# A change to a kernel

A Trainium2 kernel in Tile for eight cores. Each change is traced through the code before it is run; then its result is given, and at the end why.

## The inputs

From the reference program:

~~~python
D_MODEL = 1024
BATCH = 1
SEQ = 1024
DEPTH = 1
N_META = 16
HEAD_DIM = 64
CONV_WIDTH = D_MODEL // 4
CONV_HEADS = CONV_WIDTH // HEAD_DIM
CONV_K = 3
POOL_WIDTH = D_MODEL // 4
POOL_WINDOWS = (2, 4, 8, 16)
N_POOL_GROUPS = len(POOL_WINDOWS)
PG = POOL_WIDTH // N_POOL_GROUPS
ATTN_WIDTH = D_MODEL // 2
ATTN_HEADS = ATTN_WIDTH // HEAD_DIM
MIX_WIDTH = CONV_WIDTH + POOL_WIDTH + ATTN_WIDTH
IN_WIDTH = 3 * CONV_WIDTH + POOL_WIDTH + 3 * ATTN_WIDTH
D_FF = 4 * D_MODEL
Q_BLOCK = 128
EPS = 1e-6
SPLITS = (CONV_WIDTH, 2 * CONV_WIDTH, 3 * CONV_WIDTH,
          3 * CONV_WIDTH + POOL_WIDTH,
          3 * CONV_WIDTH + POOL_WIDTH + ATTN_WIDTH,
          3 * CONV_WIDTH + POOL_WIDTH + 2 * ATTN_WIDTH)
kernel_name = "hybrid_conv_pool_stickbreak_trunk"
_drawn_inputs = setup_float32
def setup_float32(seed: int = 0) -> dict:
    key = jax.random.key(0)
    ks = jax.random.split(key, 12)
    f32 = jnp.float32
    nrm = lambda k, s: jax.random.normal(k, s, f32)
    return {
        "x": nrm(ks[0], (BATCH, SEQ, D_MODEL)),
        "meta_tokens": nrm(ks[1], (N_META, D_MODEL)),
        "g_mix": 1.0 + 0.02 * nrm(ks[2], (DEPTH, D_MODEL)),
        "w_in": nrm(ks[3], (DEPTH, D_MODEL, IN_WIDTH)) * D_MODEL ** -0.5,
        "w_conv": nrm(ks[4], (DEPTH, CONV_K, CONV_WIDTH)) * CONV_K ** -0.5,
        "w_pool": nrm(ks[5], (DEPTH, N_POOL_GROUPS, PG, PG)) * PG ** -0.5,
        "pool_scale": 1.0 + 0.02 * nrm(ks[6], (DEPTH, POOL_WIDTH)),
        "w_out": nrm(ks[7], (DEPTH, MIX_WIDTH, D_MODEL)) * MIX_WIDTH ** -0.5,
        "g_mlp": 1.0 + 0.02 * nrm(ks[8], (DEPTH, D_MODEL)),
        "w_up": nrm(ks[9], (DEPTH, D_MODEL, D_FF)) * D_MODEL ** -0.5,
        "w_down": nrm(ks[10], (DEPTH, D_FF, D_MODEL)) * D_FF ** -0.5,
        "g_final": 1.0 + 0.02 * nrm(ks[11], (D_MODEL,)),
    }
def setup_float32(seed=0):
    import zlib
    import numpy as np
    out = dict(_drawn_inputs(seed))
    spreads = {}
    factors = {'meta_tokens': 2.744,
     'g_mix': 2.988,
     'pool_scale': 31.506,
     'g_mlp': 13.403,
     'g_final': 7.973}
    for name, (base, spread) in spreads.items():
        noise = np.random.default_rng([zlib.crc32(name.encode()), seed]).standard_normal(out[name].shape)
        drawn = base * np.exp(spread * noise) if base else spread * noise
        out[name] = __import__('jax').numpy.asarray(drawn.astype(out[name].dtype))
    for name, factor in factors.items():
        out[name] = (out[name] * factor).astype(out[name].dtype)
    return out
def setup_inputs():
    return {k: jnp.asarray(v).astype(jnp.bfloat16) for k, v in setup_float32(0).items()}
~~~

## The kernel

This version passes the check below.

~~~python
from contextlib import ExitStack
import numpy as np
import concourse.bass as bass
from concourse import mybir
from concourse.libnrt import PhysicalAddress, logical_to_physical_core_id
from concourse.masks import make_identity
from concourse.replica_groups import get_dma_mask_from_physical
F32 = mybir.dt.float32
BF = mybir.dt.bfloat16
AF = mybir.ActivationFunctionType
ALU = mybir.AluOpType
ET = mybir.EngineType
EPS = 1e-6
GROUP = [list(range(8))]
def input_shard_spec():
    return {
        "w_up": (None, None, "hbm"),
        "w_down": (None, None, "hbm"),
        "w_out": (None, None, "hbm"),
        "g_mlp": (None, "hbm"),
        "pool_scale": (None, "hbm"),
        "w_conv": (None, None, "hbm"),
        "w_pool": (None, "hbm", None, None),
        "g_final": ("hbm",),
    }
def target(arm, rank):
    logical = arm.logical - arm.logical % 8 + rank
    phys = logical_to_physical_core_id(logical, arm.node_id_4)
    mask = get_dma_mask_from_physical(arm.pa.phys, phys)
    return PhysicalAddress.from_phys(phys, node_id=arm.node_id_4), mask
def pieces_of(m):
    n = -(-(16 + 128 * m) // 512)
    base, extra = divmod(m, n)
    sizes = [base + (1 if j >= n - extra else 0) for j in range(n)]
    cuts, at = [], 0
    for s in sizes:
        cuts.append((at, at + s))
        at += s
    return cuts
def kernel(tc, ins, outs):
    nc = tc.nc
    x, meta, w_in = ins["x"], ins["meta_tokens"], ins["w_in"]
    w_up, w_down, w_out = ins["w_up"], ins["w_down"], ins["w_out"]
    out = outs[0]
    V, S, G, T, Y = nc.vector, nc.scalar, nc.gpsimd, nc.tensor, nc.sync
    pid = Y.partition_id()
    par = Y.snap(pid % 2)
    opar = Y.snap(1 - par)
    pair = Y.snap(pid // 2)
    pid_t = T.partition_id()
    win = T.snap((pid_t // 2) * 1024)
    coef = np.zeros((2, 128, 5), np.float32)
    for p in range(2):
        for half in range(2):
            w = (2, 4, 8, 16)[2 * p + half]
            for c, j in enumerate((0, 1, 2, 4, 8)):
                coef[p, 64 * half : 64 * half + 64, c] = (1.0 / w if j < w else 0.0) - (j == 0)
    coef_d = nc.inline_tensor(coef.reshape(256, 5))
    es = ExitStack()
    sb = es.enter_context(tc.sbuf_pool(name="sb", bufs=1))
    ring2 = es.enter_context(tc.sbuf_pool(name="ring2", bufs=2))
    ring3 = es.enter_context(tc.sbuf_pool(name="ring3", bufs=3))
    xpool = es.enter_context(tc.sbuf_pool(name="xp", bufs=5))
    xT = sb.tile([128, 9, 8, 128], BF, name="xT")
    yr = [sb.tile([128, 8, 64], BF, name=f"yr{t}") for t in range(2)]
    ycp_o = sb.tile([128, 2, 2, 128], BF, name="ycp_o")
    hT_o = [sb.tile([128, 4, 128], BF, name=f"hT_o{t}") for t in range(2)]
    hs_o = sb.tile([128, 2], F32, name="hs_o")
    mT_o = [[sb.tile([128, 8, 128], BF, name=f"mT_o{t}{i}") for i in range(2)] for t in range(2)]
    og = [sb.tile([128, 8, 257], mybir.dt.int32, name=f"og{t}") for t in range(2)]
    with es, tc.collective(
        replica_groups=GROUP,
        shared_outs=[
            xT[:, 5:9], yr[0][:], yr[1][:], ycp_o[:], hT_o[0][:], hT_o[1][:], hs_o[:],
            *[m[:] for mt in mT_o for m in mt], og[0][:], og[1][:],
        ],
        sems=13,
    ) as cc, tc.manual_schedule():
        S_X, S_A2A, S_YCP, S_H, S_HS, S_M, S_G = 0, 1, 3, 4, 6, 7, 11
        def pair_send(dst, src, sem):
            for arm in tc.SwitchCoreId([ET.Pool]):
                pa, mask = target(arm, (arm.logical % 8) ^ 1)
                cc.remote_dma(
                    dst, src, remote_sem=cc.sems[sem], pid=pa.pnc, routing_id=pa.rid, dma_engine_mask=mask
                )
                cc.wait_inc(cc.sems[sem], bin(mask).count("1"), acquire=[dst])
        recent = []
        def load(dst, src, paced=True):
            i = Y.dma_start(out=dst, in_=src)
            if paced and len(recent) >= 3:
                tc.add_manual_dep(
                    i.ins, recent[-3].ins.name,
                    mybir.DependencyInfo(mybir.DependencyClass.Sync, mybir.DependencyReason.DATA),
                    reason="pace",
                )
            recent.append(i)
            return i
        warm = sb.tile([1, 1], F32, name="warm")
        V.memset(warm[:], 0.0)
        xts = []
        def load_x(i):
            t_ = xpool.tile([128, 1024], BF, name="xt")
            load(t_[:], x[0, 128 * i : 128 * i + 128, :], False)
            xts.append(t_)
        load_x(0)
        S.activation(warm[:], warm[:], AF.Sigmoid)
        prow = sb.tile([20, 128], BF, name="prow")
        wblk = sb.tile([128, 128], BF, name="wblk")
        V.memset(wblk[:], 0.0)
        gf = sb.tile([128, 512], BF, name="gf")
        xm = sb.tile([16, 1024], BF, name="xm")
        for dst, src in (
            (prow[0:8, :], ins["g_mix"][0].rearrange("(a b) -> a b", b=128)),
            (prow[8:12, :], ins["g_mlp"][0].rearrange("(a b) -> a b", b=128)),
            (prow[12:13, :], ins["pool_scale"][:, :]),
            (prow[13:16, :], ins["w_conv"][0]),
            (xm[:], meta[:, :]),
        ):
            S.dma_start(out=dst, in_=src)
        ident = sb.tile([128, 128], BF, name="ident")
        make_identity(nc, ident[:])
        xo = sb.tile([128, 2, 512], BF, name="xo")
        xq = x[0].rearrange("(t q p) d -> q p t d", t=2, p=128)
        own = xpool.tile([128, 1024], BF, name="xt")
        load(own[:], xq[bass.ds(pair, 1), :, 1, :].rearrange("o p d -> (o p) d"), False)
        load(
            xo[:, 1, :], xq[bass.ds(pair, 1), :, 1, bass.ds(par * 512, 512)].rearrange("o p d -> (o p) d"), False
        )
        load(prow[16:20, :], ins["g_mix"][0].rearrange("(a b) -> a b", b=128)[bass.ds(par * 4, 4), :], False)
        load_x(1)
        w_ina = w_in[0].rearrange("(a p) n -> p a n", p=128)
        wqkv = sb.tile([128, 8, 192], BF, name="wqkv")
        for c in (1, 0, 2):
            load(wqkv[:, :, 64 * c : 64 * c + 64], w_ina[:, :, bass.ds(pid * 64 + (1024 + 512 * c), 64)], False)
        load_x(2)
        load_x(3)
        wcp = [ring2.tile([128, 4, 512], BF, name="wcp") for _ in range(2)]
        for c in (2, 1, 0, 3):
            for h in range(2):
                load(
                    wcp[h][:, :, 128 * c : 128 * c + 128],
                    w_ina[:, 4 * h : 4 * h + 4, bass.ds(par * 128 + 256 * c, 128)],
                )
        cf = sb.tile([128, 5], F32, name="cf")
        load(cf[:], coef_d[:][bass.ds(par * 128, 128), :])
        for g in range(2):
            load(
                wblk[64 * g : 64 * g + 64, 64 * g : 64 * g + 64], ins["w_pool"][0, g],
            )
        load(xo[:, 0, :], xq[bass.ds(pair, 1), :, 0, bass.ds(par * 512, 512)].rearrange("o p d -> (o p) d"))
        wo = sb.tile([128, 8, 512], BF, name="wo")
        wor = w_out[0]
        for k, row in enumerate((par * 128, par * 128 + 256, opar * 128, opar * 128 + 256)):
            load(wo[:, k, :], wor[bass.ds(row, 128), :])
        for h in range(2):
            load(
                wo[:, 4 + 2 * h : 6 + 2 * h, :],
                wor[512 + 256 * h : 768 + 256 * h, :].rearrange("(a p) n -> p a n", p=128),
            )
        load(gf[:], ins["g_final"][0:512].partition_broadcast(128))
        wu = [sb.tile([128, 8, 512], BF, name=f"wu{i}") for i in range(4)]
        w_upa = w_up[0].rearrange("(a p) n -> p a n", p=128)
        for i in range(4):
            for half, p_ in ((0, par), (1, opar)):
                for q in range(2):
                    load(
                        wu[i][:, 4 * half + 2 * q : 4 * half + 2 * q + 2, :],
                        w_upa[:, bass.ds(p_ * 4 + 2 * q, 2), 512 * i : 512 * i + 512],
                    )
        w_dna = w_down[0].rearrange("(a p) n -> p a n", p=128)
        wd = []
        def load_wd(i, tile_):
            p_ = par if i < 4 else opar
            for q in range(2):
                load(
                    tile_[:, 1024 * q : 1024 * q + 1024].rearrange("p (a n) -> p a n", a=2),
                    w_dna[:, bass.ds(p_ * 16 + (4 * (i % 4) + 2 * q), 2), :],
                )
            wd.append(tile_)
        for i in range(4):
            load_wd(i, sb.tile([128, 2048], BF, name=f"wd{i}"))
        mask = sb.tile([128, 128], BF, name="mask")
        G.memset(mask[:], 0.0)
        G.affine_select(
            out=mask[:], in_=mask[:], pattern=[[-1, 128]], compare_op=ALU.is_gt, fill=-30000.0, base=0,
            channel_multiplier=1,
        )
        mhalf = sb.tile([128, 8], F32, name="mhalf")
        G.memset(mhalf[:], -0.5)
        VV = sb.tile([128, 9, 64], BF, name="VV")
        G.memset(VV[:, 0, :], 0.0)
        NB = 3
        aa = [sb.tile([128, 9 * 128], BF, name=f"aa{i}") for i in range(NB)]
        for a_ in aa:
            G.memset(a_[:, 16:128], 0.0)
        mm = es.enter_context(tc.psum_pool(name="mm", bufs=3))
        pt = es.enter_context(tc.psum_pool(name="pt", bufs=2))
        pz = es.enter_context(tc.psum_pool(name="pz", bufs=2))
        pv = es.enter_context(tc.psum_pool(name="pv", bufs=1))
        ss = sb.tile([128, 6], F32, name="ss")
        rs = sb.tile([128, 6], F32, name="rs")
        srcs = [xm, *xts, own]
        def stat(i):
            n = 16 if i == 0 else 128
            junk = ring2.tile([128, 1024], BF, name="xn")
            S.activation(junk[0:n, :], srcs[i][0:n, :], AF.Square, accum_out=ss[0:n, i : i + 1])
        def rstd(i):
            n = 16 if i == 0 else 128
            G.tensor_scalar(rs[0:n, i : i + 1], ss[0:n, i : i + 1], 1.0 / 1024, EPS, ALU.mult, ALU.add)
            G.tensor_tensor(rs[0:n, i : i + 1], rs[0:n, i : i + 1], mhalf[0:n, 0:1], ALU.pow)
        xgs = sb.tile([128, 4, 128], BF, name="xgs")
        pc = sb.tile([128, 20], F32, name="pc")
        def params():
            pc_p = pt.tile([128, 20], BF, name="tp")
            T.transpose(pc_p[:], prow[:], ident[0:20, 0:20])
            V.tensor_copy(pc[:], pc_p[:])
        def own_tile():
            rstd(5)
            xn = ring2.tile([128, 1024], BF, name="xn")
            V.tensor_scalar(xn[:, 0:512], xo[:, 1, :], rs[:, 5:6], None, ALU.mult)
            tp = pt.tile([128, 8, 128], BF, name="tp")
            for k in range(4):
                T.transpose(tp[:, k, :], xn[:, 128 * k : 128 * k + 128], ident[:])
            for k in range(4):
                V.tensor_scalar(xgs[:, k, :], tp[:, k, :], pc[:, 16 + k : 17 + k], None, ALU.mult)
            inc = cc.remote_dma_broadcast_einops(
                xT[:, 5:9].rearrange("p j (h k) t -> p (j h) (k t)", h=2), xgs[:].rearrange("p k t -> p (k t)"),
                remote_sem=cc.sems[S_X], repeat="R p f -> S p R f",
            )
            cc.wait_inc(cc.sems[S_X], inc, acquire=[xT[:, 5:9]])
        def norm_tile(i):
            n = 16 if i == 0 else 128
            rstd(i)
            xn = ring2.tile([128, 1024], BF, name="xn")
            V.tensor_scalar(xn[0:n, :], srcs[i][0:n, :], rs[0:n, i : i + 1], None, ALU.mult)
            tp = pt.tile([128, 8, 128], BF, name="tp")
            for k in range(8):
                T.transpose(tp[:, k, 0:n], xn[0:n, 128 * k : 128 * k + 128], ident[0:n, 0:n])
            for k in range(8):
                V.tensor_scalar(xT[:, i, k, 128 - n : 128], tp[:, k, 0:n], pc[:, k : k + 1], None, ALU.mult)
        QT = sb.tile([64, 1024], BF, name="QT")
        KT = sb.tile([64, 1040], BF, name="KT")
        def project(t0, nt):
            if t0 == 0:
                kp = mm.tile([128, 512], F32, name="mm")
                for k in range(8):
                    T.matmul(
                        kp[0:64, 0:16], lhsT=wqkv[:, k, 64:128], rhs=xT[:, 0, k, 112:128],
                        start=(k == 0), stop=(k == 7),
                    )
                S.copy(KT[:, 0:16], kp[0:64, 0:16])
            n = 128 * nt
            qk = mm.tile([128, 512], F32, name="mm")
            for k in range(8):
                T.matmul(
                    qk[:, 0:n].rearrange("p (t n) -> p t n", t=nt), lhsT=wqkv[:, k, 0:128],
                    rhs=xT[:, 1 + t0 : 1 + t0 + nt, k, :], start=(k == 0), stop=(k == 7),
                )
            S.copy(QT[:, 128 * t0 : 128 * t0 + n], qk[0:64, 0:n])
            V.tensor_copy(KT[:, 16 + 128 * t0 : 16 + 128 * t0 + n], qk[64:128, 0:n])
            vp = mm.tile([128, 512], F32, name="mm")
            if t0 == 0:
                for k in range(8):
                    T.matmul(
                        vp[0:16, 256:320], lhsT=xT[:, 0, k, 112:128], rhs=wqkv[:, k, 128:192],
                        start=(k == 0), stop=(k == 7),
                    )
            for t in range(nt):
                for k in range(8):
                    T.matmul(
                        vp[:, 64 * t : 64 * t + 64], lhsT=xT[:, 1 + t0 + t, k, :], rhs=wqkv[:, k, 128:192],
                        start=(k == 0), stop=(k == 7),
                    )
            if t0 == 0:
                S.copy(VV[0:16, 0, :], vp[0:16, 256:320])
            S.copy(VV[:, 1 + t0 : 1 + t0 + nt, :].rearrange("p a b -> p (a b)"), vp[:, 0 : 64 * nt])
        ysrc = [sb.tile([128, 8, 64], BF, name=f"ysrc{t}") for t in range(2)]
        blocks = {}
        pieces = []
        for i in range(8):
            for b0, b1 in reversed(pieces_of(i + 1)):
                pieces.append((i, b0, b1))
        def stage_a(s):
            i, b0, b1 = pieces[s]
            diag = b1 == i + 1
            k0 = 0 if b0 == 0 else 16 + 128 * b0
            k1 = 16 + 128 * b1
            n = k1 - k0
            if diag:
                P_ = ring2.tile([128, 1041], F32, name="P")
                blocks[i] = P_
                V.memset(P_[:, k1 : k1 + 1], 1.0)
            P_ = blocks[i]
            a_ = aa[i % NB]
            z = pz.tile([128, 512], F32, name="z")
            if diag:
                T.matmul(
                    z[:, n - 128 : n], lhsT=ident[:], rhs=mask[:], start=True, stop=False, skip_group_check=True
                )
            T.matmul(
                z[:, 0:n], lhsT=QT[:, 128 * i : 128 * i + 128], rhs=KT[:, k0:k1], start=not diag, stop=True,
                skip_group_check=True,
            )
            p_ = ring2.tile([128, 512], F32, name="p")
            S.activation(p_[:, 0:n], z[:, 0:n], AF.Sigmoid, scale=-0.125)
            V.tensor_tensor_scan(
                P_[:, k0:k1][:, ::-1], p_[:, 0:n][:, ::-1], p_[:, 0:n][:, ::-1],
                1.0 if diag else P_[:, k1 : k1 + 1], ALU.mult, ALU.bypass,
            )
            if b0 == 0:
                G.tensor_tensor(a_[:, 0:16], P_[:, 1:17], P_[:, 0:16], ALU.subtract)
            kk = 16 + 128 * b0
            G.tensor_tensor(
                a_[:, 128 + 128 * b0 : 128 + 128 * b1], P_[:, kk + 1 : k1 + 1], P_[:, kk:k1], ALU.subtract
            )
        aTs = {}
        yvs = {}
        def stage_b(s):
            i, b0, b1 = pieces[s]
            lo = 0 if b0 == 0 else b0 + 1
            nb = b1 + 1 - lo
            tp = pt.tile([128, 8, 128], BF, name="tp")
            for b in range(nb):
                T.transpose(tp[:, b, :], aa[i % NB][:, 128 * (lo + b) : 128 * (lo + b) + 128], ident[:])
            aT = ring3.tile([128, 5, 128], BF, name="aT")
            S.copy(aT[:, 0:nb, :], tp[:, 0:nb, :])
            aTs[s] = aT
        def stage_c(s):
            i, b0, b1 = pieces[s]
            lo = 0 if b0 == 0 else b0 + 1
            nb = b1 + 1 - lo
            diag = b1 == i + 1
            if diag:
                yvs[i] = pv.tile([128, 64], F32, name="av")
            for b in reversed(range(nb)):
                T.matmul(
                    yvs[i][:], lhsT=aTs[s][:, b, :], rhs=VV[:, lo + b, :], start=(diag and b == nb - 1),
                    stop=(lo + b == 0),
                )
            if lo == 0:
                s0 = 2 * (i % 4)
                V.tensor_copy(
                    ysrc[i // 4][:, s0 : s0 + 2, :], yvs[i][:].unsqueeze(1).broadcast_to([128, 2, 64])
                )
        def send_y(t):
            inc = cc.remote_dma_broadcast_einops(
                yr[t][:], ysrc[t][:], remote_sem=cc.sems[S_A2A + t], rearrange="R p S f -> S p R f"
            )
            cc.wait_inc(cc.sems[S_A2A + t], inc, acquire=[yr[t][:]])
        dg = sb.tile([128, 3, 128], BF, name="dg")
        pw = sb.tile([128, 5, 128], BF, name="pw")
        ycp = sb.tile([128, 2, 2, 128], BF, name="ycp")
        cx = sb.tile([128, 2, 144], F32, name="cx")
        cs = sb.tile([128, 2, 144], BF, name="cs")
        cb = sb.tile([128, 2, 128], F32, name="cb")
        pin = sb.tile([128, 2, 144], BF, name="pin")
        xf = xT[:].rearrange("p j k t -> p (j k t)")
        def conv_weights():
            for j in range(3):
                G.tensor_scalar(dg[:, j, :], ident[:], pc[:, 13 + j : 14 + j], 1.0, ALU.mult, ALU.mult)
            for j in range(5):
                G.tensor_scalar(pw[:, j, :], wblk[:], cf[:, j : j + 1], 1.0, ALU.mult, ALU.mult)
        def cproj(c):
            ps_ = mm.tile([128, 512], F32, name="mm")
            for k in range(8):
                w_ = wcp[k // 4][:, k % 4, 128 * c : 128 * c + 128]
                for t in range(2):
                    T.matmul(
                        ps_[:, 144 * t + 16 : 144 * t + 144], lhsT=w_,
                        rhs=xf[:, bass.ds(win + (1024 * (1 + 4 * t) + 128 * k), 128)],
                        start=(k == 0 and t == 0), stop=(k == 7), skip_group_check=True,
                    )
                    T.matmul(
                        ps_[:, 144 * t : 144 * t + 16], lhsT=w_,
                        rhs=xf[:, bass.ds(win + (1024 * 4 * t + 128 * k + 112), 16)],
                        start=False, stop=(k == 7), skip_group_check=True,
                    )
            return ps_[:, 0:288].rearrange("p (t n) -> p t n", t=2)
        def conv_a():
            S.copy(cx[:], cproj(2))
        def conv_b():
            V.tensor_mul(cs[:], cproj(1), cx[:])
        def conv_c():
            S.copy(cb[:], cproj(0)[:, :, 16:144])
        def conv_d():
            S.copy(pin[:], cproj(3))
        psum2 = [sb.tile([128, 2, 144], BF, name=f"psum{w}") for w in (2, 4, 8)]
        def window_sums():
            for i, w in enumerate((1, 2, 4)):
                src = pin if i == 0 else psum2[i - 1]
                G.tensor_tensor(
                    psum2[i][:, :, 2 * w - 1 : 144], src[:, :, 2 * w - 1 : 144], src[:, :, w - 1 : 144 - w], ALU.add
                )
        def conv_e():
            cvp = mm.tile([128, 512], F32, name="mm")
            cv = cvp[:, 0:256].rearrange("p (t n) -> p t n", t=2)
            for j in range(3):
                T.matmul(cv, lhsT=dg[:, j, :], rhs=cs[:, :, 14 + j : 14 + j + 128], start=(j == 0), stop=(j == 2))
            V.tensor_mul(ycp[:, 0, :, :], cv, cb[:])
        def conv_f():
            plp = mm.tile([128, 512], F32, name="mm")
            pl = plp[:, 0:256].rearrange("p (t n) -> p t n", t=2)
            for c, (src, lag) in enumerate(((pin, 0), (pin, 1), (psum2[0], 2), (psum2[1], 4), (psum2[2], 8))):
                T.matmul(pl, lhsT=pw[:, c, :], rhs=src[:, :, 16 - lag : 144 - lag], start=(c == 0), stop=(c == 4))
            V.tensor_scalar(ycp[:, 1, :, :], pl, pc[:, 12:13], None, ALU.mult)
        h32 = sb.tile([128, 2, 512], F32, name="h32")
        hs = sb.tile([128, 2], F32, name="hs")
        hTm = [sb.tile([128, 4, 128], BF, name=f"hTm{t}") for t in range(2)]
        def hx(t):
            hp = mm.tile([128, 512], F32, name="mm")
            for k in range(4):
                src = ycp if k < 2 else ycp_o
                T.matmul(
                    hp[:], lhsT=src[:, k % 2, t, :], rhs=wo[:, k, :], start=(k == 0), stop=(k == 3)
                )
            V.tensor_add(h32[:, t, :], hp[:], xo[:, t, :])
        yTs = {}
        def y_transpose(t):
            tp = pt.tile([128, 8, 128], BF, name="tp")
            for c in range(4):
                T.transpose(tp[:, c, :], yr[t][:, 2 * c : 2 * c + 2, :].rearrange("p a b -> p (a b)"), ident[:])
            yT = ring2.tile([128, 512], BF, name="hb")
            V.tensor_copy(yT[:], tp[:, 0:4, :].rearrange("p a b -> p (a b)"))
            yTs[t] = yT
        hbs = {}
        def h_attn(t):
            hp = mm.tile([128, 512], F32, name="mm")
            for c in range(4):
                T.matmul(
                    hp[:], lhsT=yTs[t][:, 128 * c : 128 * c + 128], rhs=wo[:, 4 + c, :],
                    start=(c == 0), stop=(c == 3),
                )
            hb = ring2.tile([128, 512], BF, name="hb")
            V.tensor_add(hb[:], hp[:], h32[:, t, :])
            V.tensor_add(h32[:, t, :], hp[:], h32[:, t, :])
            hbs[t] = hb
        def h_transpose(t):
            tp = pt.tile([128, 8, 128], BF, name="tp")
            for k in range(4):
                T.transpose(tp[:, k, :], hbs[t][:, 128 * k : 128 * k + 128], ident[:])
            for k in range(4):
                V.tensor_scalar(hTm[t][:, k, :], tp[:, k, :], pc[:, 8 + k : 9 + k], None, ALU.mult)
            pair_send(hT_o[t][:], hTm[t][:], S_H + t)
            junk = ring2.tile([128, 512], BF, name="hb")
            S.activation(junk[:], h32[:, t, :], AF.Square, accum_out=hs[:, t : t + 1])
        mT = [[sb.tile([128, 8, 128], BF, name=f"mT{t}{i}") for i in range(2)] for t in range(2)]
        def mlp_up(t, g):
            ups = [mm.tile([128, 512], F32, name="mm") for _ in range(2)]
            for half in range(2):
                for j in range(2):
                    for kk in range(4 * half, 4 * half + 4):
                        src = hTm[t] if half == 0 else hT_o[t]
                        for f in range(4):
                            T.matmul(
                                ups[j][:, 128 * f : 128 * f + 128],
                                lhsT=wu[2 * g + j][:, kk, 128 * f : 128 * f + 128], rhs=src[:, kk % 4, :],
                                start=(kk == 0 and f == 0), stop=(kk == 7), skip_group_check=True,
                            )
            for j in range(2):
                rl = ring2.tile([128, 512], F32, name="p")
                S.activation(rl[:], ups[j][:], AF.Relu)
                V.tensor_mul(
                    mT[t][g][:, 4 * j : 4 * j + 4, :].rearrange("p a b -> p (a b)"), rl[:], rl[:]
                )
            pair_send(mT_o[t][g][:], mT[t][g][:], S_M + 2 * t + g)
        r2 = sb.tile([128, 2], F32, name="r2")
        def mlp_down(t):
            dp = mm.tile([128, 512], F32, name="mm")
            for k in range(32):
                src = mT[t][k // 8] if k < 16 else mT_o[t][(k - 16) // 8]
                T.matmul(
                    dp[:], lhsT=src[:, k % 8, :], rhs=wd[k // 4][:, 512 * (k % 4) : 512 * (k % 4) + 512],
                    start=(k == 0), stop=(k == 31),
                )
            h2 = ring2.tile([128, 512], F32, name="p")
            V.scalar_tensor_tensor(h2[:], dp[:], r2[:, t : t + 1], h32[:, t, :], ALU.mult, ALU.add)
            og_s = ring2.tile([128, 257], mybir.dt.int32, name="og_s")
            junk = ring2.tile([128, 512], BF, name="hb")
            S.activation(junk[:], h2[:], AF.Square, accum_out=og_s[:, 256:257].bitcast(F32))
            V.tensor_mul(og_s[:, 0:256].bitcast(BF), h2[:], gf[:])
            inc = cc.remote_dma_broadcast_einops(
                og[t][:], og_s[:], remote_sem=cc.sems[S_G + t], repeat="R p f -> S p R f"
            )
            cc.wait_inc(cc.sems[S_G + t], inc, acquire=[og[t][:]])
        def finish(t):
            st = sb.tile([128, 4], F32, name=f"st{t}")
            stv = og[t][:, :, 256:257].rearrange("p (a b) f -> p a b f", b=2).bitcast(F32)
            V.tensor_add(st[:].unsqueeze(2), stv[:, :, 0, :], stv[:, :, 1, :])
            V.tensor_scalar(st[:], st[:], 1.0 / 1024, EPS, ALU.mult, ALU.add)
            G.tensor_tensor(st[:], st[:], mhalf[:, 0:4], ALU.pow)
            for q in range(4):
                fin = xpool.tile([128, 1024], BF, name="xt")
                for hf in range(2):
                    src = og[t][:, 2 * q + hf, 0:256].bitcast(BF)
                    if hf == 0:
                        V.tensor_scalar(fin[:, 512 * hf : 512 * hf + 512], src, st[:, q : q + 1], None, ALU.mult)
                    else:
                        S.activation(fin[:, 512 * hf : 512 * hf + 512], src, AF.Copy, scale=st[:, q : q + 1])
                Y.dma_start(out=out[0, 512 * t + 128 * q : 512 * t + 128 * q + 128, :], in_=fin[:])
        for i in (1, 5, 0, 2, 3, 4):
            stat(i)
        params()
        norm_tile(1)
        own_tile()
        norm_tile(0)
        norm_tile(2)
        project(0, 2)
        conv_weights()
        norm_tile(3)
        norm_tile(4)
        stage_a(0)
        stage_a(1)
        project(2, 2)
        stage_a(2)
        stage_b(0)
        stage_a(3)
        stage_b(1)
        stage_c(0)
        stage_a(4)
        project(4, 4)
        fill = {
            2: conv_a, 3: conv_b, 4: conv_d, 5: conv_c, 6: conv_e, 7: conv_f,
            8: lambda: y_transpose(0), 9: lambda: hx(0), 10: lambda: h_attn(0), 11: lambda: hx(1),
            12: lambda: h_transpose(0),
        }
        late = {5: window_sums, 6: lambda: send_y(0), 8: lambda: pair_send(ycp_o[:], ycp[:], S_YCP)}
        for s in range(2, 14):
            if s + 3 < 14:
                stage_a(s + 3)
            if s in late:
                late[s]()
            if s in fill:
                fill[s]()
            if s == 11:
                for i in (4, 5):
                    load_wd(i, ring2.tile([128, 1041], F32, name="P")[:].bitcast(BF))
                for i in (6, 7):
                    load_wd(i, ring2.tile([128, 4, 512], BF, name="wcp")[:].rearrange("p a n -> p (a n)"))
            stage_b(s)
            stage_c(s - 1)
        stage_c(13)
        send_y(1)
        mlp_up(0, 0)
        y_transpose(1)
        h_attn(1)
        h_transpose(1)
        mlp_up(0, 1)
        pair_send(hs_o[:], hs[:], S_HS)
        mlp_up(1, 0)
        mlp_up(1, 1)
        V.tensor_add(r2[:], hs[:], hs_o[:])
        V.tensor_scalar(r2[:], r2[:], 1.0 / 1024, EPS, ALU.mult, ALU.add)
        V.reciprocal(r2[:], r2[:])
        mlp_down(0)
        finish(0)
        mlp_down(1)
        finish(1)
~~~

## The check

Each version is built for the chip and then run in the instruction-level simulator with its race detector on. The run must end, and the outputs must be finite and agree with the reference within bounds. A version can fail by a data race, a semaphore race, a deadlock, NaN or inf, wrong values, a read of memory that it has not written, or a refusal by the build. The simulator fills memory that was never written with NaN and refuses most reads of bytes that still belong to an earlier tile. Tile gives a tile its slot at its first write; tiles of one tag take their slots in the order in which the code first writes them, while other ready work may be reordered; a deadlock over slots is found when the kernel is built.

## Change 1, to the kernel above

~~~diff
--- before.py
+++ after.py
@@ -47,8 +47,12 @@
     par = Y.snap(pid % 2)
     opar = Y.snap(1 - par)
     pair = Y.snap(pid // 2)
-    pid_t = T.partition_id()
-    win = T.snap((pid_t // 2) * 1024)
+    pid_v = V.partition_id()
+    gcol = V.snap((pid_v % 2) * 4)
+    xcol = V.snap((pid_v % 2) * 512)
+    win_v = V.snap((pid_v // 2) * 1024)
+    pid_s = S.partition_id()
+    win_s = S.snap((pid_s // 2) * 1024)
     coef = np.zeros((2, 128, 5), np.float32)
     for p in range(2):
         for half in range(2):
@@ -104,35 +108,25 @@
             xts.append(t_)
         load_x(0)
         S.activation(warm[:], warm[:], AF.Sigmoid)
-        prow = sb.tile([20, 128], BF, name="prow")
+        pg = sb.tile([8, 128], BF, name="pg")
+        xm = sb.tile([16, 1024], BF, name="xm")
+        S.dma_start(out=pg[:], in_=ins["g_mix"][0].rearrange("(a b) -> a b", b=128))
+        S.dma_start(out=xm[:], in_=meta[:, :])
+        ident = sb.tile([128, 128], BF, name="ident")
+        make_identity(nc, ident[:])
         wblk = sb.tile([128, 128], BF, name="wblk")
         V.memset(wblk[:], 0.0)
-        gf = sb.tile([128, 512], BF, name="gf")
-        xm = sb.tile([16, 1024], BF, name="xm")
-        for dst, src in (
-            (prow[0:8, :], ins["g_mix"][0].rearrange("(a b) -> a b", b=128)),
-            (prow[8:12, :], ins["g_mlp"][0].rearrange("(a b) -> a b", b=128)),
-            (prow[12:13, :], ins["pool_scale"][:, :]),
-            (prow[13:16, :], ins["w_conv"][0]),
-            (xm[:], meta[:, :]),
-        ):
-            S.dma_start(out=dst, in_=src)
-        ident = sb.tile([128, 128], BF, name="ident")
-        make_identity(nc, ident[:])
         xo = sb.tile([128, 2, 512], BF, name="xo")
         xq = x[0].rearrange("(t q p) d -> q p t d", t=2, p=128)
         own = xpool.tile([128, 1024], BF, name="xt")
         load(own[:], xq[bass.ds(pair, 1), :, 1, :].rearrange("o p d -> (o p) d"), False)
-        load(
-            xo[:, 1, :], xq[bass.ds(pair, 1), :, 1, bass.ds(par * 512, 512)].rearrange("o p d -> (o p) d"), False
-        )
-        load(prow[16:20, :], ins["g_mix"][0].rearrange("(a b) -> a b", b=128)[bass.ds(par * 4, 4), :], False)
         load_x(1)
         w_ina = w_in[0].rearrange("(a p) n -> p a n", p=128)
         wqkv = sb.tile([128, 8, 192], BF, name="wqkv")
-        for c in (1, 0, 2):
+        for c in (1, 0):
             load(wqkv[:, :, 64 * c : 64 * c + 64], w_ina[:, :, bass.ds(pid * 64 + (1024 + 512 * c), 64)], False)
         load_x(2)
+        load(wqkv[:, :, 128:192], w_ina[:, :, bass.ds(pid * 64 + 2048, 64)], False)
         load_x(3)
         wcp = [ring2.tile([128, 4, 512], BF, name="wcp") for _ in range(2)]
         for c in (2, 1, 0, 3):
@@ -141,13 +135,15 @@
                     wcp[h][:, :, 128 * c : 128 * c + 128],
                     w_ina[:, 4 * h : 4 * h + 4, bass.ds(par * 128 + 256 * c, 128)],
                 )
+        prow = sb.tile([8, 128], BF, name="prow")
         cf = sb.tile([128, 5], F32, name="cf")
+        load(prow[5:8, :], ins["w_conv"][0])
+        load(prow[4:5, :], ins["pool_scale"][:, :])
         load(cf[:], coef_d[:][bass.ds(par * 128, 128), :])
         for g in range(2):
-            load(
-                wblk[64 * g : 64 * g + 64, 64 * g : 64 * g + 64], ins["w_pool"][0, g],
-            )
-        load(xo[:, 0, :], xq[bass.ds(pair, 1), :, 0, bass.ds(par * 512, 512)].rearrange("o p d -> (o p) d"))
+            load(wblk[64 * g : 64 * g + 64, 64 * g : 64 * g + 64], ins["w_pool"][0, g])
+        load(prow[0:4, :], ins["g_mlp"][0].rearrange("(a b) -> a b", b=128))
+        load(xo[:], xq[bass.ds(pair, 1), :, :, bass.ds(par * 512, 512)].rearrange("o p t d -> (o p) t d"))
         wo = sb.tile([128, 8, 512], BF, name="wo")
         wor = w_out[0]
         for k, row in enumerate((par * 128, par * 128 + 256, opar * 128, opar * 128 + 256)):
@@ -157,6 +153,7 @@
                 wo[:, 4 + 2 * h : 6 + 2 * h, :],
                 wor[512 + 256 * h : 768 + 256 * h, :].rearrange("(a p) n -> p a n", p=128),
             )
+        gf = sb.tile([128, 512], BF, name="gf")
         load(gf[:], ins["g_final"][0:512].partition_broadcast(128))
         wu = [sb.tile([128, 8, 512], BF, name=f"wu{i}") for i in range(4)]
         w_upa = w_up[0].rearrange("(a p) n -> p a n", p=128)
@@ -200,44 +197,53 @@
         ss = sb.tile([128, 6], F32, name="ss")
         rs = sb.tile([128, 6], F32, name="rs")
         srcs = [xm, *xts, own]
+        junks = []
         def stat(i):
             n = 16 if i == 0 else 128
-            junk = ring2.tile([128, 1024], BF, name="xn")
+            junk = sb.tile([128, 1024], BF, name="junk") if not junks else junks[0]
+            junks.append(junk)
             S.activation(junk[0:n, :], srcs[i][0:n, :], AF.Square, accum_out=ss[0:n, i : i + 1])
         def rstd(i):
             n = 16 if i == 0 else 128
             G.tensor_scalar(rs[0:n, i : i + 1], ss[0:n, i : i + 1], 1.0 / 1024, EPS, ALU.mult, ALU.add)
             G.tensor_tensor(rs[0:n, i : i + 1], rs[0:n, i : i + 1], mhalf[0:n, 0:1], ALU.pow)
         xgs = sb.tile([128, 4, 128], BF, name="xgs")
-        pc = sb.tile([128, 20], F32, name="pc")
-        def params():
-            pc_p = pt.tile([128, 20], BF, name="tp")
-            T.transpose(pc_p[:], prow[:], ident[0:20, 0:20])
-            V.tensor_copy(pc[:], pc_p[:])
-        def own_tile():
-            rstd(5)
+        gm = sb.tile([128, 8], F32, name="gm")
+        pc = sb.tile([128, 8], F32, name="pc")
+        def params(dst, src):
+            pc_p = pt.tile([128, 8], BF, name="tp")
+            T.transpose(pc_p[:], src[:], ident[0:8, 0:8])
+            V.tensor_copy(dst[:], pc_p[:])
+        xns = {}
+        tps = {}
+        def scaled(i):
+            n = 16 if i == 0 else 128
             xn = ring2.tile([128, 1024], BF, name="xn")
-            V.tensor_scalar(xn[:, 0:512], xo[:, 1, :], rs[:, 5:6], None, ALU.mult)
+            if i == 5:
+                V.tensor_scalar(xn[:, 0:512], own[:, bass.ds(xcol, 512)], rs[:, 5:6], None, ALU.mult)
+            else:
+                V.tensor_scalar(xn[0:n, :], srcs[i][0:n, :], rs[0:n, i : i + 1], None, ALU.mult)
+            xns[i] = xn
+        def transposed(i):
+            n = 16 if i == 0 else 128
             tp = pt.tile([128, 8, 128], BF, name="tp")
-            for k in range(4):
-                T.transpose(tp[:, k, :], xn[:, 128 * k : 128 * k + 128], ident[:])
-            for k in range(4):
-                V.tensor_scalar(xgs[:, k, :], tp[:, k, :], pc[:, 16 + k : 17 + k], None, ALU.mult)
+            for k in range(4 if i == 5 else 8):
+                T.transpose(tp[:, k, 0:n], xns[i][0:n, 128 * k : 128 * k + 128], ident[0:n, 0:n])
+            tps[i] = tp
+        def gained(i):
+            n = 16 if i == 0 else 128
+            if i == 5:
+                g_ = gm[:, bass.ds(gcol, 4)].unsqueeze(2).broadcast_to([128, 4, 128])
+                V.tensor_tensor(xgs[:], tps[i][:, 0:4, :], g_, ALU.mult)
+            else:
+                g_ = gm[:].unsqueeze(2).broadcast_to([128, 8, n])
+                V.tensor_tensor(xT[:, i, :, 128 - n : 128], tps[i][:, :, 0:n], g_, ALU.mult)
+        def send_x():
             inc = cc.remote_dma_broadcast_einops(
                 xT[:, 5:9].rearrange("p j (h k) t -> p (j h) (k t)", h=2), xgs[:].rearrange("p k t -> p (k t)"),
                 remote_sem=cc.sems[S_X], repeat="R p f -> S p R f",
             )
             cc.wait_inc(cc.sems[S_X], inc, acquire=[xT[:, 5:9]])
-        def norm_tile(i):
-            n = 16 if i == 0 else 128
-            rstd(i)
-            xn = ring2.tile([128, 1024], BF, name="xn")
-            V.tensor_scalar(xn[0:n, :], srcs[i][0:n, :], rs[0:n, i : i + 1], None, ALU.mult)
-            tp = pt.tile([128, 8, 128], BF, name="tp")
-            for k in range(8):
-                T.transpose(tp[:, k, 0:n], xn[0:n, 128 * k : 128 * k + 128], ident[0:n, 0:n])
-            for k in range(8):
-                V.tensor_scalar(xT[:, i, k, 128 - n : 128], tp[:, k, 0:n], pc[:, k : k + 1], None, ALU.mult)
         QT = sb.tile([64, 1024], BF, name="QT")
         KT = sb.tile([64, 1040], BF, name="KT")
         def project(t0, nt):
@@ -357,24 +363,26 @@
         xf = xT[:].rearrange("p j k t -> p (j k t)")
         def conv_weights():
             for j in range(3):
-                G.tensor_scalar(dg[:, j, :], ident[:], pc[:, 13 + j : 14 + j], 1.0, ALU.mult, ALU.mult)
+                G.tensor_scalar(dg[:, j, :], ident[:], pc[:, 5 + j : 6 + j], 1.0, ALU.mult, ALU.mult)
             for j in range(5):
                 G.tensor_scalar(pw[:, j, :], wblk[:], cf[:, j : j + 1], 1.0, ALU.mult, ALU.mult)
+        xw = sb.tile([128, 8, 2, 144], BF, name="xw")
+        def window(t):
+            for first, n, at in ((0, 16, 112), (1, 128, 0)):
+                base = 1024 * (4 * t + first)
+                if t == 0:
+                    src = xf[:, bass.ds(win_v + base, 1024)].rearrange("p (k n) -> p k n", k=8)[:, :, at : at + n]
+                    V.tensor_copy(xw[:, :, t, 16 * first : 16 * first + n], src)
+                else:
+                    src = xf[:, bass.ds(win_s + base, 1024)].rearrange("p (k n) -> p k n", k=8)[:, :, at : at + n]
+                    S.copy(xw[:, :, t, 16 * first : 16 * first + n], src)
         def cproj(c):
             ps_ = mm.tile([128, 512], F32, name="mm")
             for k in range(8):
-                w_ = wcp[k // 4][:, k % 4, 128 * c : 128 * c + 128]
-                for t in range(2):
-                    T.matmul(
-                        ps_[:, 144 * t + 16 : 144 * t + 144], lhsT=w_,
-                        rhs=xf[:, bass.ds(win + (1024 * (1 + 4 * t) + 128 * k), 128)],
-                        start=(k == 0 and t == 0), stop=(k == 7), skip_group_check=True,
-                    )
-                    T.matmul(
-                        ps_[:, 144 * t : 144 * t + 16], lhsT=w_,
-                        rhs=xf[:, bass.ds(win + (1024 * 4 * t + 128 * k + 112), 16)],
-                        start=False, stop=(k == 7), skip_group_check=True,
-                    )
+                T.matmul(
+                    ps_[:, 0:288], lhsT=wcp[k // 4][:, k % 4, 128 * c : 128 * c + 128],
+                    rhs=xw[:, k].rearrange("p t n -> p (t n)"), start=(k == 0), stop=(k == 7),
+                )
             return ps_[:, 0:288].rearrange("p (t n) -> p t n", t=2)
         def conv_a():
             S.copy(cx[:], cproj(2))
@@ -402,7 +410,7 @@
             pl = plp[:, 0:256].rearrange("p (t n) -> p t n", t=2)
             for c, (src, lag) in enumerate(((pin, 0), (pin, 1), (psum2[0], 2), (psum2[1], 4), (psum2[2], 8))):
                 T.matmul(pl, lhsT=pw[:, c, :], rhs=src[:, :, 16 - lag : 144 - lag], start=(c == 0), stop=(c == 4))
-            V.tensor_scalar(ycp[:, 1, :, :], pl, pc[:, 12:13], None, ALU.mult)
+            V.tensor_scalar(ycp[:, 1, :, :], pl, pc[:, 4:5], None, ALU.mult)
         h32 = sb.tile([128, 2, 512], F32, name="h32")
         hs = sb.tile([128, 2], F32, name="hs")
         hTm = [sb.tile([128, 4, 128], BF, name=f"hTm{t}") for t in range(2)]
@@ -439,7 +447,7 @@
             for k in range(4):
                 T.transpose(tp[:, k, :], hbs[t][:, 128 * k : 128 * k + 128], ident[:])
             for k in range(4):
-                V.tensor_scalar(hTm[t][:, k, :], tp[:, k, :], pc[:, 8 + k : 9 + k], None, ALU.mult)
+                V.tensor_scalar(hTm[t][:, k, :], tp[:, k, :], pc[:, k : k + 1], None, ALU.mult)
             pair_send(hT_o[t][:], hTm[t][:], S_H + t)
             junk = ring2.tile([128, 512], BF, name="hb")
             S.activation(junk[:], h32[:, t, :], AF.Square, accum_out=hs[:, t : t + 1])
@@ -497,20 +505,30 @@
                     else:
                         S.activation(fin[:, 512 * hf : 512 * hf + 512], src, AF.Copy, scale=st[:, q : q + 1])
                 Y.dma_start(out=out[0, 512 * t + 128 * q : 512 * t + 128 * q + 128, :], in_=fin[:])
-        for i in (1, 5, 0, 2, 3, 4):
+        order = (1, 5, 0, 2, 3, 4)
+        for i in order:
             stat(i)
-        params()
-        norm_tile(1)
-        own_tile()
-        norm_tile(0)
-        norm_tile(2)
-        project(0, 2)
+        for i in order[:4]:
+            rstd(i)
+        params(gm, pg)
+        scaled(1)
+        for j, i in enumerate(order):
+            if j + 1 < 6:
+                scaled(order[j + 1])
+            transposed(i)
+            gained(i)
+            if i == 0:
+                for ii in order[4:]:
+                    rstd(ii)
+                send_x()
+            if i == 3:
+                project(0, 2)
+                stage_a(0)
+                stage_a(1)
+        project(2, 2)
+        params(pc, prow)
         conv_weights()
-        norm_tile(3)
-        norm_tile(4)
-        stage_a(0)
-        stage_a(1)
-        project(2, 2)
+        window(0)
         stage_a(2)
         stage_b(0)
         stage_a(3)
@@ -518,6 +536,7 @@
         stage_c(0)
         stage_a(4)
         project(4, 4)
+        window(1)
         fill = {
             2: conv_a, 3: conv_b, 4: conv_d, 5: conv_c, 6: conv_e, 7: conv_f,
             8: lambda: y_transpose(0), 9: lambda: hx(0), 10: lambda: h_attn(0), 11: lambda: hx(1),
~~~

### Trace

1. The diff, hunk by hunk.
 - Registers: T's `win` goes. V gains `gcol`, `xcol`, `win_v`; S gains `win_s`.
 - Loads: `pg` [8,128] takes g_mix; `prow` shrinks to [8,128], loaded later on Y. `xo` becomes one load, the V slice of wqkv is split off, and `wblk`, `ident`, `gf` move.
 - `stat` writes one `junk` tile instead of the "xn" ring.
 - `params(dst, src)` is called twice, for `gm` and for `pc` [128,8].
 - `own_tile`/`norm_tile` become `scaled`, `transposed`, `gained`, `send_x`.
 - `window(t)` fills `xw` [128,8,2,144]; `cproj` becomes eight matmuls of 288 columns.
 - `pc` columns are renumbered; the main order is rewritten.

2. Registers. Is any old name still read? `win` and `pid_t` occurred only in the old `cproj`, whose new body has neither. Each new value is used on its own engine: `xcol` and `gcol` in V instructions, `win_v` in `V.tensor_copy`, `win_s` in `S.copy`. No register crosses engines.

3. Parameter rows. The writers are `prow[0:4]` from g_mlp (512 local values, 4 rows), `prow[4:5]` from pool_scale (128 values), and `prow[5:8]` from w_conv (3 rows). All eight rows are written before `params(pc, prow)` transposes them through `ident[0:8, 0:8]` to [128,8]. The readers are `pc[:, 5 + j : 6 + j]` with j to 2 (column 7), `pc[:, 4:5]`, and `pc[:, k : k + 1]` with k 0..3. Those match conv, pool and g_mlp. `gm` comes from `pg`, so gm[p,a] = g_mix[128a+p]. `conv_weights()` is called after `params(pc, prow)`, so the new columns exist when it runs.

4. Moved loads. `xq` is [4,128,2,1024]; the slice is [1,128,2,512], rearranged to [128,2,512], the shape of `xo`. Did anything read `xo[:, 1, :]` early? Only the old `own_tile`; the first reader of `xo` now is `hx`, at s = 9. The wqkv V slice starts at pid*64 + 2048, which equals 1024 + 512*2, and fills columns 128:192; with c = 1, 0 all 192 columns are filled. The wblk diagonal loads still follow its V memset in code. These close by the index arithmetic.

5. Own tile. The old source was x rows t=1, q=pair, columns par*512. `own` holds that whole row block, and `own[:, bass.ds(xcol, 512)]` with xcol 0 or 512 ends at 1024 at most. `gm[:, bass.ds(gcol, 4)]` takes columns 0..3 or 4..7, the same as the old `prow[16:20]` rows. `srcs = [xm, *xts, own]` puts own at 5.

6. Legality of `gained`. `V.tensor_tensor` has one PSUM input (bf16) and one SBUF input (gm, fp32, step 0 along n). The Trainium skill, on PSUM, allows a VectorE instruction at most one PSUM tensor input and reads of any dtype. Shapes: i = 5 has [128,4,128] throughout; i = 1..4 has [128,8,128]; i = 0 has `xT[:, 0, :, 112:128]` and `tps[0][:, :, 0:16]`, [128,8,16]. The transposes write tp[:, k, 0:16] for all eight k, so no unwritten PSUM is read; 16 is even and the starts are word-aligned, so the paired 2-byte transpose writes land in place.

7. The pipelined loop, order 1,5,0,2,3,4.
 - Before it: rstd(1), rstd(5), rstd(0), rstd(2), params(gm), scaled(1) in xn slot 0.
 - j=0: scaled(5) in slot 1, transposed(1), gained(1).
 - j=1: scaled(0) needs slot 0, last read by transposed(1), already issued. Then transposed(5), gained(5).
 - j=2: scaled(2) in slot 1 after transposed(5); gained(0); rstd(3), rstd(4); send_x.
 - j=3: scaled(3); rstd(3) was issued at j=2.
 - j=4: scaled(4), transposed(3), gained(3), project(0,2), stage_a(0), stage_a(1).
 - j=5: transposed(4), gained(4).
 Could a slot cycle form? Each xn reuse waits on transposes already earlier in T's order, and tp, with two buffers, waits on V reads earlier in V's order. None points forward.

8. Is `project(0, 2)` early? It reads xT tiles 0, 1, 2, all gained by j=3. `stage_a(0)` and `stage_a(1)` are pieces (0,0,1) and (1,0,2), reading KT up to 16+256 = 272, which project(0,2) writes (16 + 256). `stage_a(2)` is (2,0,3) and follows project(2,2), whose tiles 3 and 4 are both gained. Its three mm tiles reuse slots evacuated by S and V copies already issued.

9. `send_x`. It reads all of `xgs`, written by gained(5) at j=1. The wait on S_X has the same increments as before. Could it hang across cores? The data of each core's send come only from its own loads and statistics, and the send is issued before its wait; no `cc.wait_inc` stands ahead of it.

10. The shared `junk`. Six S activations write it and nobody reads it. They are same-engine overwrites in a tracked tile. The `if not junks else junks[0]` form creates it once, and `stat(0)` writes 16 rows of it.

11. `window`. The old offsets were win + 1024*(1+4t) + 128k for 128 columns, and win + 4096t + 128k + 112 for 16. The new read takes 1024 elements from win + 1024*(4t+first), views them [8,128], and slices at:at+n.
 - t=0, first=0, pair 0: tile 0, columns 112:128, exactly what gained(0) wrote. Are the unwritten columns 0..111 read? The slice `[:, :, at : at + n]` removes them.
 - t=0, first=1, pair 3: tile 4, gained earlier.
 - t=1, first=1, pair 3: 3072 + 5120 + 1024 = 9216, the exact width of xf. The old last read ended there too.
 Destinations are 0:16 and 16:144 of each t, so 144 columns are covered, with no gap in xw.

12. Ordering of `window(1)` against remote data. It reads tiles 4..8 on S. `cc.wait_inc(..., acquire=[xT[:, 5:9]])` was traced earlier, so the S reads come after that acquire on the same tensor. `window(0)` on V touches only tiles 0..4 at run time; if its register offset is taken to span all of xT, it also waits for the arrival, which by step 9 is likely to come. Whether tracking is exact or wide is not printed; either way the order is kept, provided a register offset is never taken as narrower than its range.

13. `cproj`. rhs `xw[:, k]` flattens to 288 contiguous bf16, under the 512 limit; the output is 1152 bytes in one bank. `start=(k == 0)` covers all 288 columns once, and k=7 stops. One group per mm tile, so no other group's bits are cleared. The first call is conv_a at s=2, after both windows. Result layout (t, n) is unchanged for cx, cs, cb, pin.

14. Space. Growth is xw 4608 + junk 2048 + pg 256 + gm 32 bytes, less 48 for pc: about 7 KiB. The tiles of the passing version add to about 195,600 bytes, giving about 202,500 against roughly 212,992: a margin near 10 KiB. PSUM stays 3+2+2+1 = 8 banks.

15. Weighing. No fault was met. The riskiest new access is `window`'s register-addressed read of xT on V and S; it closes by `[:, :, at : at + n]` for unwritten columns and by the `acquire=[xT[:, 5:9]]` ahead of it for remote bytes. What remains is a builder objection to a register-offset view that is sliced again or broadcast. The forecast is a pass.

Verdict before the run: it passes the check (chance of passing: 85 in 100).

### Result

The version passed the check.

## Why change 1 passed

A near version read memory that it had not written, or went out of bounds:

~~~text
concourse.bass_interp.WorkerFailure: Worker process crashed during simulation: 1 (exit code 1), 2 (exit code 1), 4 (exit code 1), 5 (exit code 1), 6 (exit code 1), 7 (exit code 1), 8 (exit code 1)
Worker 1 raised RuntimeError: Attempt to read data for sbuf tensor rs_248 (id: 52) accessed memory that's uninitialized
(The other workers' errors are in this exception's `raised`, and on stderr.)
~~~

From that version to this one:

~~~diff
--- before.py
+++ after.py
@@ -509,5 +509,5 @@
         for i in order:
             stat(i)
-        for i in order[:3]:
+        for i in order[:4]:
             rstd(i)
         params(gm, pg)
@@ -519,5 +519,5 @@
             gained(i)
             if i == 0:
-                for ii in order[3:]:
+                for ii in order[4:]:
                     rstd(ii)
                 send_x()
~~~

The version holds because each column of `rs` has its writer issued before `scaled` reads it. The loop runs one tile ahead: in the pass for i = 0 (the third of `order = (1, 5, 0, 2, 3, 4)`), `scaled(order[j + 1])` is `scaled(2)`, and it stands above the `if i == 0:` block. `for i in order[:4]:` therefore has to include tile 2; it issues `rstd(1)`, `rstd(5)`, `rstd(0)`, `rstd(2)` before the loop. The block then issues `rstd(3)` and `rstd(4)`, and `scaled(3)` follows in the next pass, `scaled(4)` in the one after.

The near version had `order[:3]` and `order[3:]`. There `rstd(2)` came in the i = 0 block, after `scaled(2)` had read `rs[0:n, 2:3]`. Tile takes dependencies in the order of the code, so a write traced later cannot feed that read. The message names `rs_248` as uninitialized. It does not name the column; the code leaves only column 2, since columns 1, 5 and 0 were written before the loop, and columns 3 and 4 were still written before their readers. The rule comes from the code order and the message: the simulator refuses a VectorE read of bytes never written.

On a chip. No chip run of this version is shown, and a pass in the simulator leaves that open.

The trace in hindsight. The forecast was right. Step 7 decided it: it puts `rstd(2)` before the loop and `scaled(2)` at j=2, and closes tile 3 with "rstd(3) was issued at j=2". Its list for j=2 has `scaled(2)` ahead of `rstd(3)`, but it does not remark that a batch without tile 2 would fail there, which is the narrow place.

Step 2 is false in "`win` and `pid_t` occurred only in the old `cproj`": `pid_t` occurred only in the definition of `win`, and `win` alone in `cproj`; the conclusion stands. Step 8 is false in "Its three mm tiles reuse slots": `project(2, 2)` takes two mm tiles, since `kp` is made only for `t0 == 0`, and the three of `project(0, 2)` are the first of their tag and reuse nothing; its conclusion on the order stands. The space figures of step 14 recount correctly: growth 6,896 bytes, total about 202,500.

Step 12 rests on unprinted tracking of register offsets, and step 15 keeps a doubt about a builder objection to the views. The pass settles both for the checker. Step 15 ranks `window` as the riskiest access, above the `rs` order.

To carry over. When a loop is pipelined so that the next tile's scaling is issued ahead of the current tile's work, list for each pass the index read ahead and check that its statistic is written above that read, especially where the statistics are split between a batch before the loop and one inside it.
